# A change to a kernel

A Trainium2 kernel in raw Bass. Each change is traced through the code before it is run; then its result is given, and at the end why.

## The inputs

From the reference program:

~~~python
D_MODEL = 2048
BATCH = 1
SEQ = 256
DEPTH = 2
N_HEADS_MLA = 8
QK_NOPE_DIM = 128
QK_ROPE_DIM = 64
V_HEAD_DIM = 128
Q_LORA_RANK = 512
KV_LORA_RANK = 256
D_MLA = N_HEADS_MLA * V_HEAD_DIM
ROPE_THETA = 10000.0
Q_BLOCK = 128
POOL_WINDOWS = (2, 4, 8, 16)
N_POOL_GROUPS = 4
POOL_GROUP_DIM = 128
D_POOL = N_POOL_GROUPS * POOL_GROUP_DIM
N_CONV_HEADS = 4
CONV_HEAD_DIM = 128
D_CONV = N_CONV_HEADS * CONV_HEAD_DIM
CONV_WIDTH = 3
D_MIX = D_MLA + D_POOL + D_CONV
SPLIT_SIZES = (Q_LORA_RANK, KV_LORA_RANK, QK_ROPE_DIM, D_MLA, D_POOL, D_POOL, D_CONV, D_CONV, D_CONV, D_CONV)
D_IN_PROJ = sum(SPLIT_SIZES)
LN_EPS = 1e-5
RMS_EPS = 1e-6
DEEPNORM_ALPHA = (2 * DEPTH) ** 0.25
DEEPNORM_BETA = (8 * DEPTH) ** -0.25
DEPTH_2 = 1
HEAD_DIM = D_MODEL // 16
FOX_HEADS = 6
SWA_HEADS = 6
SWA_KV_HEADS = 2
MEM_HEADS = 4
MEM_LEN = 256
WINDOW = 128
D_FF = 5632
EPS = 1e-6
NEG_INF = -1e30
FOX_W = FOX_HEADS * HEAD_DIM
SWA_Q_W = SWA_HEADS * HEAD_DIM
MEM_W = MEM_HEADS * HEAD_DIM
def setup_inputs(seed=0):
    out = dict(first_inputs(seed))
    for name, value in second_inputs(seed + 1).items():
        if name != "x":
            out[name + "_2"] = value
    return out
def setup_inputs(seed=0):
    import zlib
    import numpy as np
    out = dict(_drawn_inputs(seed))
    spreads = {}
    factors = {'emb_ln_g': 4.604,
     'emb_ln_b': 4.037,
     'q_norm_g': 8.0,
     'kv_norm_g': 8.0,
     'pool_scale': 3.94,
     'b_out': 18.048,
     'ln_g': 3.582,
     'ln_b': 2.944,
     'ffn1_norm_2': 6.46,
     'mix_norm_2': 6.278,
     'mem_norm_2': 8.0,
     'fox_q_gain_2': 8.0,
     'fox_k_gain_2': 8.0,
     'swa_q_gain_2': 8.0,
     'swa_k_gain_2': 8.0,
     'swa_sinks_2': 31.352,
     'mem_q_gain_2': 8.0,
     'mem_k_gain_2': 8.0,
     'ffn2_norm_2': 7.394}
    for name, (base, spread) in spreads.items():
        noise = np.random.default_rng([zlib.crc32(name.encode()), seed]).standard_normal(out[name].shape)
        drawn = base * np.exp(spread * noise) if base else spread * noise
        out[name] = __import__('jax').numpy.asarray(drawn.astype(out[name].dtype))
    for name, factor in factors.items():
        out[name] = (out[name] * factor).astype(out[name].dtype)
    return out
~~~

## The kernel

This version passes the check below. Parts that the changes do not touch are left out, as marked.

~~~python
from contextlib import ExitStack
import numpy as np
import concourse.bass as bass
from concourse import mybir
F32 = mybir.dt.float32
F32R = mybir.dt.float32r
I32 = mybir.dt.int32
ALU = mybir.AluOpType
ACT = mybir.ActivationFunctionType
AX = mybir.AxisListType
P = 128
D = 2048
S = 256
KT = D // P
TB = S // P
DEPTH = 2
HEADS = 8
ROPE = 64
QLAT, KVLAT = 512, 256
KQ, KKV = QLAT // P, KVLAT // P
GROUPS = 4
WINDOWS = (2, 4, 8, 16)
FOX, SWA, SWA_KV, MEM = 6, 6, 2, 4
SWA_WINDOW = 128
FF = 5632
FT = FF // P
CHUNKS = 2
CT = FT // CHUNKS
HALF = CT // 2
LN_EPS, RMS_EPS = 1e-5, 1e-6
ALPHA = (2 * DEPTH) ** 0.25
MLA_SCALE = (128 + ROPE) ** -0.5
HEAD_SCALE = 128 ** -0.5
NEG = -1e30
FAR = 1e32
INV_2PI = float(1 / (2 * np.pi))
MAGIC = 1.5 * 2.0 ** 23
PI_A = 6.28125
PI_B = float(np.float32(np.round((2 * np.pi - PI_A) * 2 ** 20) / 2 ** 20))
PI_C = float(2 * np.pi - PI_A - PI_B)
PI_IN = float(np.nextafter(np.float32(np.pi), np.float32(0)))
COLUMNS, AT = [], {}
def _column(name, width):
    AT[name] = (sum(w for _, w in COLUMNS), width)
    COLUMNS.append((name, width))
# ... lines 46 to 53 left out
NPAR = sum(w for _, w in COLUMNS)
class Region:
    def __init__(self, name, slabs, pieces, tiles, groups):
        self.name, self.n, self.pieces, self.tiles, self.groups = name, slabs, pieces, tiles, groups
        self.blocks = sum(pieces)
def plan():
    regions = [Region("mem_k", 4, (8, 8), 4, 2), Region("mem_v", 4, (8, 8), TB, 2)]
# ... lines 61 to 66 left out
    for part in (1, 2):
# ... lines 68 to 70 left out
        for c in range(CHUNKS):
            regions += [Region(f"up{part}{c}", 2 * CT, (8, 8), 2 * CT, 2),
                        Region(f"down{part}{c}", 2 * KT, (6, 5), KT, 2)]
    s = t = g = pairs = 0
    used = {}
    for r in regions:
        r.s0, r.t0, r.g0 = s, t, g
        s, t, g = s + r.n, t + r.tiles, g + r.n * r.groups
        r.kind = next((k for n, k in (("up", "tile"), ("down", "down"), ("uq", "uq"), ("uk", "uk"), ("uv", "uv"),
                                      ("pool", "pool"), ("mem_v", "natural"), ("nat", "natural"))
                       if r.name.startswith(n)), "tile")
        r.layer = int(r.name[-1]) if r.name[-1].isdigit() else 0
# ... lines 83 to 88 left out
        used[r.array] = r.a0 + r.n
        r.looped = r.name.startswith(("up", "down"))
        r.first = 4 if r.name in ("up10", "up20") else 0
        if r.looped:
            assert r.s0 % 4 == 0 and r.t0 % 2 == 0
        r.pair0 = pairs
        if r.name.startswith("up"):
# ... lines 96 to 98 left out
REGIONS = plan()
REG = {r.name: r for r in REGIONS}
ORDER = [r.name for r in REGIONS]
SLABS = REGIONS[-1].s0 + REGIONS[-1].n
GROUPS_ALL = REGIONS[-1].g0 + REGIONS[-1].n * REGIONS[-1].groups
RAW = 4
SPLIT = 2
def region_of(s):
    return next(r for r in REGIONS if r.s0 <= s < r.s0 + r.n)
def released(s, piece):
    r = region_of(s)
    at = r.g0 + (s - r.s0) * r.groups
    if r.name[:2] == "uv" or piece == 1:
        return at + r.groups
    return at + {2: 1, 3: 1, 8: 4, 4: 2}[r.groups]
NORMS = ([("mem", False, True), ("emb", True, True)]
         + [(f"ln{layer}", True, layer < DEPTH - 1) for layer in range(DEPTH)]
         + [("ffn1", False, True), ("mix", False, True), ("ffn2", False, True)])
NORM = {}
for _i, (_n, _m, _s) in enumerate(NORMS):
    NORM[_n] = dict(i=_i, mean=_m, split=_s, means=sum(x[1] for x in NORMS[:_i]), splits=sum(x[2] for x in NORMS[:_i]))
MEM_STEPS = {("mem_k", 2): [("square", 0)], ("mem_k", 3): [("headnorm", 0)],
             ("mem_v", 0): [("square", 1)], ("mem_v", 1): [("headnorm", 1)]}
def layer_steps(layer):
    steps = {}
    def put(slot, *step):
        for name, first in (("in_a", 0), ("uq", 16), ("uk", 20), ("uv", 21), ("in_b", 23), ("pool", 47)):
            r = REG[f"{name}{layer}"]
            if first <= slot < first + r.n:
                steps.setdefault((r.name, slot - first), []).append(step)
# ... lines 129 to 145 left out
MLA_ALL = DEPTH * HEADS
FOX0, SWA0, MEM0 = 4, 10, 0
PAIRS = ["mem_q", "mem_q", "fox_k", "fox_q", "fox_k", "fox_q", "fox_k", "fox_q", "swa_k", "swa_q", "swa_q", "swa_q"]
def mix_steps():
    steps = {}
    def put(slot, *step):
        where = ("nat", slot) if slot < 8 else ("heads", slot - 8) if slot < 32 else ("after", slot - 32)
        steps.setdefault(where, []).append(step)
    def head(slot, n):
        put(slot, "scores", MLA_ALL + n)
        put(slot + 1, "turn", MLA_ALL + n)
        put(slot + 2, "mixv", MLA_ALL + n)
# ... lines 158 to 170 left out
def in_order(steps):
    rank = {"mixv": 0, "turn": 1, "silu": 2, "square": 3, "headnorm": 3}
    return {k: sorted(v, key=lambda x: rank.get(x[0], 4)) for k, v in steps.items()}
STEPS = dict(MEM_STEPS)
# ... lines 175 to 177 left out
STEPS = in_order(STEPS)
AFTER = max(k[1] for k in STEPS if k[0] == "after") + 1
def build(nc, t):
    with ExitStack() as ctx:
        cursor = [(nc.sbuf_base + 31) // 32 * 32]
        def at(name, shape, dt, offset=None):
            size = int(np.prod(shape[1:])) * 4
            if offset is None:
                offset = cursor[0]
                cursor[0] += (size + 31) // 32 * 32
            return nc.alloc_sbuf_tensor_at(name, shape, dt, offset=offset)
        raw = at("raw", [P, RAW, 16 * P], F32)
        high = at("high", [P, SPLIT, 16 * P], F32R)
        low = at("low", [P, SPLIT, 16 * P], F32R)
        xs = at("xs", [P, KT, 2 * S], F32R)
        x = at("x", [P, KT, S], F32)
# ... lines 194 to 197 left out
        KB = 1024
# ... lines 199 to 242 left out
        def bank(name, shape):
            return ctx.enter_context(nc.psum_tensor(name, shape, F32))
# ... lines 245 to 249 left out
        def sem(name):
            return ctx.enter_context(nc.semaphore(name))
        loaded = [sem(f"loaded{i}") for i in range(RAW)]
        highs = sem("highs")
        lows_a = sem("lows_a")
        lows_b = sem("lows_b")
# ... lines 256 to 281 left out
        def p_(name, i=0, n=1):
            o, w = AT[name]
            assert i + n <= w
            return par[:, o + i:o + i + n]
        ident = p_("ident", 0, P)
        ones = p_("ones", 0, P)
        def blocks_of(name):
            return p_(name, 0, TB * S).rearrange("p (b s) -> p b s", b=TB)
        upto, causal, dist = blocks_of("upto"), blocks_of("causal"), blocks_of("dist")
        def walk(eng, slot, between, chain=None):
            for name in ORDER:
                r = REG[name]
                between(name)
                if r.looped:
                    first = r.first
                    for k in range(first):
                        slot(r, k, None)
                    runs = (r.n - first) // 4 - 1
                    with eng.Fori(0, runs) as i:
                        if chain:
                            chain.enter(i, r)
                        for k in range(first, first + 4):
                            slot(r, k, i)
                        if chain:
                            chain.leave(runs, r)
                    for k in range(first + 4 * runs, r.n):
                        slot(r, k, None)
                else:
                    for k in range(r.n):
                        slot(r, k, None)
            between("end")
        def val(base, per, i):
            return base if i is None else i * per + base
        def following(r, k, i):
            if i is not None or k + 1 < r.n:
                return r, k + 1, i
            at_ = ORDER.index(r.name) + 1
            return (REG[ORDER[at_]], 0, None) if at_ < len(ORDER) else None
        def free_after(r, k, i, piece):
            if i is not None:
                return val(r.g0 + (k - 2) * r.groups + piece + 1, 4 * r.groups, i)
            s = r.s0 + k - SPLIT
            return released(s, piece) if s >= 0 else None
        def wait_slot_free(eng, r, k, i, piece):
            v = free_after(r, k, i, piece)
            if v is not None:
                eng.wait_ge(products, v)
        def steps_at(r, k, i):
            return STEPS.get((r.name, k), []) if i is None else []
        def after_steps(name):
            return [x for k in range(AFTER) for x in STEPS.get(("after", k), [])] if name == "mixout" else []
        def norms_before(name):
            return {"mem_k": ["mem"], "in_a0": ["emb"], "in_a1": ["ln0"], "up10": ["ln1", "ffn1"],
                    "nat": ["mix"], "up20": ["ffn2"]}.get(name, [])
        def mix_split(name):
            return {"out0": 0, "out1": 1, "mixout": 2}.get(name)
        def tiles_done(r, k, i):
            T = r.t0
            if r.kind == "tile":
                return [(k, 4, r.g0 + 2 * k + 2, 8)]
            if r.kind == "down":
                return [(k // 2, 2, r.g0 + 2 * k + 2, 8)] if k % 2 else []
            at_ = r.g0 + r.groups * k
            if r.kind == "uq":
                return [(3 * k + m, 0, at_ + 1 + m, 0) for m in range(3)]
            if r.kind in ("uk", "pool"):
                return [(m, 0, at_ + 1 + m, 0) for m in range(r.groups)]
            if r.kind == "uv":
                return [(TB * k + m, 0, at_ + 1 + m, 0) for m in range(TB)]
            return [(TB * (k // 4) + m, 0, at_ + 2, 0) for m in range(TB)] if k % 4 == 3 else []
        def natural_dest(r, tile):
            dest = {"mem_v": memv, "nat": v_nat}.get(r.name, v_mla)
            c = tile // TB
            return dest[:, tile % TB, 512 * c:512 * (c + 1)]
# ... lines 356 to 390 left out
        def blocks_seen(kind):
            return [(b, c) for b in range(TB) for c in range(TB) if kind == "mem" or c <= b]
        def pair_of(p):
            if p < 2:
                return memk[:, 2 * p:2 * p + 2, :], "mem_k"
            return feat[:, 2 * (p - 2):2 * (p - 2) + 2, :], PAIRS[p - 2]
        def pair_stored(p):
            return REG["mem_k"].t0 + 2 * p + 2 if p < 2 else REG["heads"].t0 + 2 * (p - 2) + 2
        def flat(a):
            return a.rearrange("p b s -> p (b s)")
        def norm_ready(name):
            return {"ffn1": (normed_t, KT * (NORM["ln1"]["i"] + 1)),
                    "mix": (stored, REG["nat"].t0), "ffn2": (stored, REG["up20"].t0), "mem": (mem_in, 16),
                    "emb": (x_in, 16), "ln0": (stored, REG["in_a1"].t0), "ln1": (stored, REG["up10"].t0)}[name]
        def gate_stored(n):
            layer, m = n // 16, n % 16
            if m < 8:
                return REG[f"in_a{layer}"].t0 + 8 + m + 1
            g, e = (m - 8) // 2, (m - 8) % 2
            return REG[f"in_b{layer}"].t0 + 6 * g + (4 if e == 0 else 6)
        block = ctx.enter_context(nc.Block())
        @block.sync
        def _(eng):
            eng.dma_start(memx[:, :, :], t["mem"]).then_inc(mem_in, 16)
            eng.dma_start(par[:, :], t["par"]).then_inc(par_in, 16)
            eng.dma_start(pos[:, :], t["positions"]).then_inc(pos_in, 16)
            def slot(r, k, i):
                s = r.s0 + k
                if i is not None or s >= RAW:
                    eng.wait_ge(lows_a, val(s - RAW + 1, 4, i))
                    eng.wait_ge(lows_b, val(s - RAW + 1, 4, i))
                eng.dma_start(raw[:, s % RAW, 0:r.blocks * P],
                              t[r.array][val(r.a0 + k, 4, i), :, :]).then_inc(loaded[s % RAW], 16)
                if r.name == "mem_k" and k == 3:
                    eng.dma_start(x[:, :, :], t["x"]).then_inc(x_in, 16)
                    eng.dma_start(wf[:, :], t["wf"]).then_inc(wf_in, 16)
            def between(name):
                if name == "end":
                    eng.wait_ge(stored, REGIONS[-1].t0 + REGIONS[-1].tiles)
                    eng.dma_start(t["out"], x[:, :, :]).then_inc(out_done, 16)
                    eng.wait_ge(out_done, 16)
            walk(eng, slot, between)
        @block.tensor
        def _(eng):
            def product(bank_, hi, lo, moving, start, stop):
                eng.matmul(bank_[:, :], hi, moving, start=start, stop=False)
                return eng.matmul(bank_[:, S:2 * S], lo, moving[:, 0:S], start=False, stop=stop)
            def product_natural(bank_, still, hi, lo, b, start, stop):
                xh, xl = still[:, b * P:(b + 1) * P], still[:, S + b * P:S + (b + 1) * P]
                eng.matmul(bank_[:, :], xh, hi, start=start, stop=False)
                eng.matmul(bank_[:, :], xl, hi, start=False, stop=False)
                return eng.matmul(bank_[:, :], xh, lo, start=False, stop=stop)
            def sum_over_features(out, tiles):
                for n, a in enumerate(tiles):
                    last = eng.matmul(out, ones, a, start=(n == 0), stop=(n == len(tiles) - 1))
                return last
            def slot(r, k, i):
                for step in steps_at(r, k, i):
                    do(*step)
                s = r.s0 + k
                pos_ = s % SPLIT
                def piece_ready(piece):
                    eng.wait_ge((lows_a, lows_b)[piece], val(s + 1, 4, i))
                def bank_free(tile, per):
                    if r.t0 + tile >= 2:
                        eng.wait_ge(stored, val(r.t0 + tile - 1, per, i))
                    return acc[(r.t0 + tile) % 2]
                def hl(b):
                    b += (8 - r.pieces[0]) * (b >= r.pieces[0])
                    return high[:, pos_, b * P:(b + 1) * P], low[:, pos_, b * P:(b + 1) * P]
                if r.kind == "tile":
                    a = bank_free(k, 4)
                    for b in range(KT):
                        if b % 8 == 0:
                            piece_ready(b // 8)
                        if k == 0 and mix_split(r.name) is not None and b % 4 == 0:
                            eng.wait_ge(mix_l, 4 * mix_split(r.name) + b // 4 + 1)
                        if k == 0 and norms_before(r.name):
                            eng.wait_ge(split_l, KT * NORM[norms_before(r.name)[-1]]["splits"] + b + 1)
                        last = product(a, *hl(b), xs[:, b, :], b == 0, b == KT - 1)
                        if b % 8 == 7:
                            last.then_inc(products, 1)
                elif r.kind == "down":
                    half = k % 2
                    eng.wait_ge(hidden_done, r.hidden0 + HALF * (half + 1))
                    a = bank_free(k // 2, 2) if not half else acc[(r.t0 + k // 2) % 2]
                    for b in range(HALF):
                        if b in (0, r.pieces[0]):
                            piece_ready(int(b > 0))
                        last = product(a, *hl(b), hidden[:, HALF * half + b, :], half == 0 and b == 0,
                                       half == 1 and b == HALF - 1)
                        if b in (r.pieces[0] - 1, HALF - 1):
                            last.then_inc(products, 1)
                elif r.kind in ("uq", "uk"):
                    eng.wait_ge(lat_ready, r.layer + 1)
                    per, src = (KQ, 0) if r.kind == "uq" else (KKV, KQ)
                    for m in range(r.groups):
                        a = bank_free(k * r.groups + m, 0)
                        for b in range(per):
                            if m * per + b in (0, r.pieces[0]):
                                piece_ready(int(m * per + b > 0))
                            last = product(a, *hl(m * per + b), lats[:, src + b, :], b == 0, b == per - 1)
                        last.then_inc(products, 1)
                elif r.kind == "pool":
                    piece_ready(0)
                    piece_ready(1)
                    for g in range(GROUPS):
                        a = bank_free(g, 0)
                        eng.wait_ge(pool_ready, GROUPS * r.layer + g + 1)
                        product(a, *hl(g), pooled[:, g, :], True, True).then_inc(products, 1)
                elif r.kind == "uv":
                    piece_ready(0)
                    piece_ready(1)
                    for b in range(TB):
                        a = bank_free(TB * k + b, 0)
                        for c in range(KKV):
                            w = slice(c * 8 * P, c * 8 * P + 512)
                            last = product_natural(a, lats[:, KQ + c, :], high[:, pos_, w], low[:, pos_, w], b,
                                                   c == 0, c == KKV - 1)
                        last.then_inc(products, 1)
                else:
                    if k == 0 and norms_before(r.name):
                        eng.wait_ge(split_l, KT * (NORM[norms_before(r.name)[-1]]["splits"] + 1))
                    for piece in range(2):
                        piece_ready(piece)
                        for b in range(TB):
                            tile = TB * (k // 4) + b
                            a = bank_free(tile, 0) if k % 4 == 0 and piece == 0 else acc[(r.t0 + tile) % 2]
                            for c in range(2 * piece, 2 * piece + 2):
                                w = slice(c * 512, (c + 1) * 512)
                                kt = 4 * (k % 4) + c
                                last = product_natural(a, xs[:, kt, :], high[:, pos_, w], low[:, pos_, w], b,
                                                       kt == 0, kt == KT - 1)
                        last.then_inc(products, 1)
            def do(kind, *a):
                if kind == "lat_scale":
                    eng.wait_ge(lat_sq_done, a[0] + 1)
                    sum_over_features(sums[:, 0:S], [lat_sq[:, n, :] for n in range(KQ)])
                    sum_over_features(sums[:, S:2 * S], [lat_sq[:, n, :] for n in range(KQ, KQ + KKV)])\
                        .then_inc(lat_sums, 1)
                elif kind == "headnorm":
                    p = a[0]
                    eng.wait_ge(pair_sq, p + 1)
                    if p:
                        eng.wait_ge(pair_var, p)
                    if p == 2:
                        eng.wait_ge(decay_done, FOX)
                    eng.matmul(sums[:, :], ones, scale_a[:, :], start=True, stop=True).then_inc(pair_sum, 1)
                elif kind == "forget":
                    eng.wait_ge(split_l, KT * (NORM["mix"]["splits"] + 1))
                    eng.wait_ge(wf_split, 1)
                    for b in range(TB):
                        out_ = sums[:, 8 * b:8 * b + FOX]
                        for kt in range(KT):
                            xh, xl = xs[:, kt, b * P:(b + 1) * P], xs[:, kt, S + b * P:S + (b + 1) * P]
                            eng.matmul(out_, xh, wfh[:, kt, :], start=(kt == 0), stop=False)
                            eng.matmul(out_, xl, wfh[:, kt, :], start=False, stop=False)
                            last = eng.matmul(out_, xh, wfl[:, kt, :], start=False, stop=(kt == KT - 1))
                    last.then_inc(logits, 1)
                elif kind == "decay":
                    h = a[0]
                    eng.wait_ge(logf, 1)
                    if h == 0:
                        for b in range(TB):
                            for c in range(TB):
                                last = eng.matmul(sums[:, 8 * b:8 * b + FOX], upto[:, c, b * P:(b + 1) * P],
                                                  fz[:, 0, c, :], start=(c == 0), stop=(c == TB - 1))
                        last.then_inc(cum_sum, 1)
                        eng.wait_ge(cum_done, 1)
                    else:
                        eng.wait_ge(decay_done, h)
                    for c in range(TB):
                        last = eng.matmul(sums[:, 0:S], lf_rows[:, h, c, :], upto[:, c, :],
                                          start=(c == 0), stop=(c == TB - 1))
                    last.then_inc(decay_sum, 1)
                elif kind == "scores":
                    n = a[0]
                    what, h, qk, _, _ = head_spec(n)
                    if n >= 2:
                        eng.wait_ge(shifted, n - 1)
                    if what == "mla":
                        layer = n // HEADS
                        eng.wait_ge(stored, REG[f"in_b{layer}"].t0)
                        eng.wait_ge(roped, 2 * layer + 2)
                    else:
                        eng.wait_ge(stored, REG["heads"].t0)
                        p = {"mem": h // 2, "fox": 3 + 2 * (h // 2), "swa": 9 + h // 2}[what]
                        eng.wait_ge(pair_done, 2 + p + 1)
                    for b in range(TB):
                        for m, (qc, kc) in enumerate(qk):
                            last = eng.matmul(score[n % 2][:, b, :], qc[:, b * P:(b + 1) * P], kc,
                                              start=(m == 0), stop=(m == len(qk) - 1))
                    last.then_inc(scores_done, 1)
                elif kind == "turn":
                    n = a[0]
                    eng.wait_ge(probs, 2 * n + 2)
                    if n:
                        eng.wait_ge(turned_s, n)
                    for b, c in blocks_seen(head_spec(n)[0]):
                        last = eng.transpose(turn_ps[:, c, b * P:(b + 1) * P], prob[:, n % 2, b, c * P:(c + 1) * P], ident)
                    last.then_inc(turns, 1)
                elif kind == "mixv":
                    n = a[0]
                    what, _, _, v, _ = head_spec(n)
                    eng.wait_ge(turned_s, n + 1)
                    if n:
                        eng.wait_ge(head_out, n)
                    o_ = 0 if what == "mem" else P
                    eng.matmul(head_ps[:, 0:S], v[0], turned[:, 0, :], start=True, stop=False)
                    eng.matmul(head_ps[:, o_:S], v[1], turned[:, 1, o_:S], start=False, stop=True).then_inc(mixed, 1)
            def norm(name):
                c = NORM[name]
                if c["mean"]:
                    eng.wait_ge(*norm_ready(name))
                    if name == "emb":
                        eng.wait_ge(pair_var, 2)
                    sum_over_features(sums[:, 0:S], [x[:, kt, :] for kt in range(KT)]).then_inc(mean_sum, 1)
                for kt in range(KT):
                    if kt % 4 == 0:
                        eng.wait_ge(squares, 4 * c["i"] + kt // 4 + 1)
                    last = eng.matmul(sums[:, S:2 * S], ones, square[:, kt, :], start=(kt == 0), stop=(kt == KT - 1))
                last.then_inc(sumsq, 1)
            def between(name):
                if name == "mem_k":
                    eng.wait_ge(par_in, 16)
                for step in after_steps(name):
                    do(*step)
                for n in norms_before(name):
                    norm(n)
            walk(eng, slot, between)
        @block.scalar
        def _(eng):
            def split_high(r, k, i):
                s = r.s0 + k
                eng.wait_ge(loaded[s % RAW], val(16 * (s // RAW + 1), 16, i))
                for piece, n in enumerate(r.pieces):
                    wait_slot_free(eng, r, k, i, piece)
                    at_ = piece * r.pieces[0] * P
                    eng.activation(high[:, s % SPLIT, piece * 8 * P:(8 * piece + n) * P],
                                   raw[:, s % RAW, at_:at_ + n * P], ACT.Copy).then_inc(highs, 1)
            def slot(r, k, i):
                nxt = following(r, k, i)
                if nxt:
                    split_high(*nxt)
                for step in steps_at(r, k, i):
                    do(*step)
                for tile, per, prod_, pper in tiles_done(r, k, i):
                    T = r.t0 + tile
                    eng.wait_ge(products, val(prod_, pper, i))
                    if r.kind in ("natural", "uv"):
                        eng.activation(natural_dest(r, tile)[:, 0:S], acc[T % 2][:, 0:S], ACT.Copy)\
                            .then_inc(low_ready, 1)
                        continue
                    if T >= 2:
                        eng.wait_ge(stored, val(T - 1, per, i))
                    eng.activation(lowsum[:, T % 2, :], acc[T % 2][:, S:2 * S], ACT.Copy,
                                   scale=0.5 if r.kind == "down" else 1.0).then_inc(low_ready, 1)
                    if r.name[:2] == "up" and k % 2 == 0:
                        pair = r.pair0 + k // 2
                        eng.wait_ge(stored, val(T + 1, per, i))
                        if i is not None or pair:
                            eng.wait_ge(hidden_done, val(pair, 2, i))
                        eng.activation(silu_g[:, :], gate[:, :], ACT.Silu).then_inc(silu_done, 1)
            def do(kind, *a):
                if kind == "lat_square":
                    eng.wait_ge(stored, REG[f"in_a{a[0]}"].t0 + KQ + KKV)
                    eng.activation(lat_sq[:, :, :], lat[:, 0:KQ + KKV, :], ACT.Square).then_inc(lat_sq_done, 1)
                elif kind == "lat_scale":
                    eng.wait_ge(lat_var, a[0] + 1)
                    eng.activation(scale_b[:, :], scale_a[:, :], ACT.Sqrt).then_inc(lat_root, 1)
                elif kind == "silu":
                    n, dest = a
                    eng.wait_ge(stored, gate_stored(n))
                    if n:
                        eng.wait_ge(gated, n)
                    eng.activation(up[:, :], mix[:, dest, :], ACT.Exp, scale=-1.0).then_inc(gate_exp, 1)
                elif kind == "square":
                    p = a[0]
                    eng.wait_ge(stored, pair_stored(p))
                    if p:
                        eng.wait_ge(pair_done, p)
                    eng.activation(scale_a[:, :], flat(pair_of(p)[0]), ACT.Square).then_inc(pair_sq, 1)
                elif kind == "headnorm":
                    p = a[0]
                    eng.wait_ge(pair_var, p + 1)
                    eng.activation(scale_a[:, :], scale_b[:, :], ACT.Ln).then_inc(pair_ln, 1)
                    eng.wait_ge(pair_ln, p + 1)
                    eng.activation(scale_a[:, :], scale_a[:, :], ACT.Exp, scale=-0.5).then_inc(pair_exp, 1)
                elif kind == "forget":
                    eng.wait_ge(logit_in, 1)
                    eng.activation(fz[:, 2, :, :], fz[:, 1, :, :], ACT.Exp).then_inc(soft_exp, 1)
                    eng.wait_ge(soft_exp, 1)
                    eng.activation(fz[:, 3, :, :], fz[:, 2, :, :], ACT.Ln, bias=1.0).then_inc(soft_ln, 1)
                elif kind == "scores":
                    n = a[0]
                    what, h, _, _, _ = head_spec(n)
                    eng.wait_ge(negmax, n + 1)
                    for b in range(TB):
                        eng.activation(prob[:, n % 2, b, :], prob[:, n % 2, b, :], ACT.Exp,
                                       bias=stat[:, n % 2, b:b + 1], accum_out=stat[:, n % 2, 2 + b:3 + b])\
                            .then_inc(exps, 1)
                    if what == "swa":
                        eng.activation(stat[:, n % 2, 4:6], stat[:, n % 2, 0:2], ACT.Exp, bias=p_("sinks", h))\
                            .then_inc(sink_exp, 1)
                elif kind == "turn":
                    n = a[0]
                    eng.wait_ge(turns, n + 1)
                    if n:
                        eng.wait_ge(mixed, n)
                    if head_spec(n)[0] == "mem":
                        eng.activation(flat(turned[:, :, :]), flat(turn_ps[:, :, :]), ACT.Copy).then_inc(turned_s, 1)
                    else:
                        eng.activation(turned[:, 0, :], turn_ps[:, 0, :], ACT.Copy)
                        eng.activation(turned[:, 1, P:S], turn_ps[:, 1, P:S], ACT.Copy).then_inc(turned_s, 1)
            def norm(name):
                c = NORM[name]
                src = memx if name == "mem" else normed if c["mean"] else x
                y = x if c["mean"] else normed
                if not c["mean"]:
                    eng.wait_ge(*norm_ready(name))
                for n in range(4):
                    if c["mean"]:
                        eng.wait_ge(centered, 4 * c["means"] + n + 1)
                    eng.activation(square[:, 4 * n:4 * n + 4, :], src[:, 4 * n:4 * n + 4, :], ACT.Square)\
                        .then_inc(squares, 1)
                eng.wait_ge(variance, c["i"] + 1)
                eng.activation(scale_b[:, 0:S], scale_a[:, 0:S], ACT.Sqrt).then_inc(root, 1)
                if c["split"]:
                    for kt in range(KT):
                        eng.wait_ge(normed_t, KT * c["i"] + kt + 1)
                        eng.activation(xs[:, kt, 0:S], y[:, kt, :], ACT.Copy).then_inc(split_h, 1)
            def between(name):
                if name == "mem_k":
                    eng.wait_ge(par_in, 16)
                    split_high(REG[name], 0, None)
                    eng.wait_ge(angles, 1)
                    eng.activation(sin[:, :], ang[:, 0, :], ACT.Sin)
                    eng.activation(cos[:, :], ang[:, 1, :], ACT.Sin).then_inc(tables, 1)
                for step in after_steps(name):
                    do(*step)
                if mix_split(name) is not None:
                    n = mix_split(name)
                    if n < DEPTH:
                        eng.wait_ge(head_out, HEADS * (n + 1))
                        eng.wait_ge(mix_final, n + 1)
                    else:
                        eng.wait_ge(head_out, MLA_ALL + FOX + SWA + MEM)
                    eng.wait_ge(products, REG[name].g0)
                    for c in range(4):
                        eng.activation(xs[:, 4 * c:4 * c + 4, 0:S], mix[:, 4 * c:4 * c + 4, :], ACT.Copy)\
                            .then_inc(mix_h, 1)
                for n in norms_before(name):
                    norm(n)
            walk(eng, slot, between)
        @block.vector
        def _(eng):
            chain = Chain(eng, dve_order)
            step_ = chain.step
            def split_low(r, k, i):
                s = r.s0 + k
                w = slice(8 * P, (8 + r.pieces[1]) * P)
                eng.wait_ge(highs, val(2 * s + 2, 8, i))
                eng.tensor_tensor(low[:, s % SPLIT, w], raw[:, s % RAW, r.pieces[0] * P:r.blocks * P], high[:, s % SPLIT, w].bitcast(F32),
                                  ALU.subtract).then_inc(lows_b, 1)
            def slot(r, k, i):
                nxt = following(r, k, i)
                if nxt:
                    split_low(*nxt)
                for step in steps_at(r, k, i):
                    do(*step)
                for tile, per, prod_, pper in tiles_done(r, k, i):
                    store(r, k, i, tile, per)
            def store(r, k, i, tile, per):
                T = r.t0 + tile
                first, second = acc[T % 2][:, 0:S], lowsum[:, T % 2, :]
                eng.wait_ge(low_ready, val(T + 1, per, i))
                def done(ins, and_wait=False):
                    ins.then_inc(stored, 1)
                    if and_wait:
                        eng.wait_ge(stored, val(T + 1, per, i))
                if r.kind in ("natural", "uv"):
                    done(eng.tensor_copy(natural_dest(r, tile)[:, S:2 * S], acc[T % 2][:, S:2 * S]))
                elif r.name[:2] == "up":
                    if k % 2 == 0:
                        done(eng.tensor_tensor(gate[:, :], first, second, ALU.add))
                        return
                    hid = val(k // 2, 2, i)
                    done(eng.tensor_tensor(up[:, :], first, second, ALU.add), True)
                    eng.wait_ge(silu_done, val(r.pair0 + k // 2 + 1, 2, i))
                    step_(eng.tensor_tensor(hidden[:, hid, 0:S], silu_g[:, :], up[:, :], ALU.mult))
                    step_(eng.tensor_tensor(prod[:, :], silu_g[:, :], up[:, :], ALU.mult))
                    eng.tensor_tensor(hidden[:, hid, S:2 * S], prod[:, :], hidden[:, hid, 0:S].bitcast(F32),
                                      ALU.subtract).then_inc(hidden_done, 1)
                    eng.wait_ge(hidden_done, val(r.pair0 + k // 2 + 1, 2, i))
                elif r.kind == "down":
                    xt = x[:, val(tile, per, i), :]
                    step_(eng.scalar_tensor_tensor(out=xt, in0=first, scalar=0.5, in1=xt, op0=ALU.mult, op1=ALU.add))
                    done(eng.tensor_tensor(xt, xt, second, ALU.add))
                elif r.name[:3] == "out":
                    xt = x[:, tile, :]
                    step_(eng.scalar_tensor_tensor(out=xt, in0=xt, scalar=ALPHA, in1=first, op0=ALU.mult, op1=ALU.add))
                    done(eng.scalar_tensor_tensor(out=xt, in0=second, scalar=p_("b_out", KT * r.layer + tile), in1=xt,
                                                  op0=ALU.add, op1=ALU.add))
                elif r.name == "mixout":
                    xt = x[:, tile, :]
                    step_(eng.tensor_tensor(xt, first, xt, ALU.add))
                    done(eng.tensor_tensor(xt, xt, second, ALU.add))
                elif r.kind == "pool":
                    done(eng.tensor_tensor(gate[:, :], first, second, ALU.add), True)
                    ins = eng.scalar_tensor_tensor(out=mix[:, 8 + tile, :], in0=gate[:, :],
                                                   scalar=p_("pool_s", GROUPS * r.layer + tile),
                                                   in1=mix[:, 8 + tile, :], op0=ALU.mult, op1=ALU.mult)
                    if tile == GROUPS - 1:
                        ins.then_inc(mix_final, 1)
                    else:
                        step_(ins)
                else:
                    done(eng.tensor_tensor(tile_dest(r, tile), first, second, ALU.add))
            def rotate(x1, x2, c, s_, tmp, out1, out2, last):
                step_(eng.tensor_tensor(tmp[0], x1, c, ALU.mult))
                step_(eng.tensor_tensor(tmp[1], x2, s_, ALU.mult))
                step_(eng.tensor_tensor(tmp[2], x2, c, ALU.mult))
                step_(eng.tensor_tensor(tmp[3], x1, s_, ALU.mult))
                step_(eng.tensor_tensor(out1, tmp[0], tmp[1], ALU.subtract))
                eng.tensor_tensor(out2, tmp[2], tmp[3], ALU.add).then_inc(roped, 1)
                eng.wait_ge(roped, last)
            def do(kind, *a):
                if kind == "lat_scale":
                    layer = a[0]
                    eng.wait_ge(lat_sums, layer + 1)
                    step_(eng.tensor_scalar(scale_a[:, 0:S], sums[:, 0:S], 1.0 / QLAT, RMS_EPS, ALU.mult, ALU.add))
                    eng.tensor_scalar(scale_a[:, S:2 * S], sums[:, S:2 * S], 1.0 / KVLAT, RMS_EPS, ALU.mult, ALU.add)\
                        .then_inc(lat_var, 1)
                    eng.wait_ge(lat_root, layer + 1)
                    step_(eng.reciprocal(scale_a[:, :], scale_b[:, :]))
                    for n in range(KQ + KKV):
                        g, o_ = (p_("q_g", KQ * layer + n), 0) if n < KQ else (p_("kv_g", KKV * layer + n - KQ), S)
                        step_(eng.scalar_tensor_tensor(out=lat[:, n, :], in0=lat[:, n, :], scalar=g,
                                                       in1=scale_a[:, o_:o_ + S], op0=ALU.mult, op1=ALU.mult))
                elif kind == "lat_split":
                    n = KQ + KKV
                    step_(eng.tensor_copy(lats[:, :, 0:S], lat[:, 0:n, :]))
                    eng.tensor_tensor(lats[:, :, S:2 * S], lat[:, 0:n, :], lats[:, :, 0:S].bitcast(F32), ALU.subtract)\
                        .then_inc(lat_ready, 1)
                elif kind == "rope_k":
                    layer = a[0]
                    eng.wait_ge(tables, 1)
                    eng.wait_ge(stored, REG[f"in_a{layer}"].t0 + 8)
                    rotate(lat[:, 6, :], lat[:, 7, :], cos[:, :], sin[:, :], [rope_u[:, n, :] for n in range(4)],
                           kr[:, 0, :], kr[:, 1, :], 2 * layer + 1)
                elif kind == "rope_q":
                    layer = a[0]
                    wide = [tt[:, :].unsqueeze(1).to_broadcast([P, 2, S]) for tt in (cos, sin)]
                    eng.wait_ge(stored, REG[f"uk{layer}"].t0)
                    rotate(q[:, 8:10, :], q[:, 10:12, :], *wide, [rope_t[:, n, :, :] for n in range(4)],
                           q[:, 8:10, :], q[:, 10:12, :], 2 * layer + 2)
                elif kind == "silu":
                    n, dest = a
                    eng.wait_ge(gate_exp, n + 1)
                    step_(eng.tensor_scalar(prod[:, :], up[:, :], 1.0, None, ALU.add))
                    step_(eng.reciprocal(gate[:, :], prod[:, :]))
                    eng.tensor_tensor(mix[:, dest, :], mix[:, dest, :], gate[:, :], ALU.mult).then_inc(gated, 1)
                    eng.wait_ge(gated, n + 1)
                elif kind == "conv":
                    layer, g = a
                    def tap(w):
                        return p_("conv", (3 * layer + w) * GROUPS + g)
                    eng.wait_ge(stored, REG[f"in_b{layer}"].t0 + 6 * g + 3)
                    u, y = branch[:, 4, :], branch[:, 5, :]
                    step_(eng.tensor_tensor(u, branch[:, 0, :], branch[:, 1, :], ALU.mult))
                    step_(eng.tensor_scalar(y, u, tap(2), None, ALU.mult))
                    for back in (1, 2):
                        step_(eng.scalar_tensor_tensor(out=y[:, back:S], in0=u[:, 0:S - back], scalar=tap(2 - back),
                                                       in1=y[:, back:S], op0=ALU.mult, op1=ALU.add))
                    step_(eng.tensor_tensor(y, y, branch[:, 2, :], ALU.mult))
                    step_(eng.tensor_tensor(mix[:, 12 + g, :], mix[:, 12 + g, :], y, ALU.mult))
                elif kind == "pool":
                    layer, g = a
                    w = WINDOWS[g]
                    src = branch[:, 3, :]
                    eng.wait_ge(stored, REG[f"in_b{layer}"].t0 + 6 * g + 5)
                    cur, back, n = src, 1, 0
                    while back < w:
                        nxt = branch[:, 6 + n % 2, :]
                        step_(eng.tensor_tensor(nxt[:, back:S], cur[:, back:S], cur[:, 0:S - back], ALU.add))
                        step_(eng.tensor_copy(nxt[:, 0:back], cur[:, 0:back]))
                        cur, back, n = nxt, back * 2, n + 1
                    y = branch[:, 6 + n % 2, :]
                    step_(eng.scalar_tensor_tensor(out=y[:, w:S], in0=cur[:, w:S], scalar=1.0 / w, in1=src[:, w:S],
# ... lines 880 to 1015 left out
            def between(name):
                if name == "mem_k":
                    split_low(REG[name], 0, None)
                    rope_angles()
                    for g in ("fox_q", "swa_q", "mem_q"):
                        step_(eng.tensor_scalar(p_(g), p_(g), HEAD_SCALE, None, ALU.mult))
                    step_(eng.tensor_scalar(neg_sink[:, :], p_("sinks", 0, SWA), -1.0, None, ALU.mult))
                if name == "in_a0":
                    eng.wait_ge(wf_in, 16)
                    flat_h = wfh[:, :, :].rearrange("p k f -> p (k f)")
                    step_(eng.tensor_copy(flat_h, wf[:, :]))
                    eng.tensor_tensor(wfl[:, :, :].rearrange("p k f -> p (k f)"), wf[:, :], flat_h.bitcast(F32),
                                      ALU.subtract).then_inc(wf_split, 1)
                for step in after_steps(name):
                    do(*step)
                if mix_split(name) is not None:
                    n = mix_split(name)
                    for c in range(4):
                        eng.wait_ge(mix_h, 4 * n + c + 1)
                        w = slice(4 * c, 4 * c + 4)
                        eng.tensor_tensor(xs[:, w, S:2 * S], mix[:, w, :], xs[:, w, 0:S].bitcast(F32), ALU.subtract)\
                            .then_inc(mix_l, 1)
                for n in norms_before(name):
                    norm(n)
            walk(eng, slot, between, chain)
        @block.gpsimd
        def _(eng):
            def split_low(r, k, i):
                s = r.s0 + k
                w = slice(0, r.pieces[0] * P)
                eng.wait_ge(highs, val(2 * s + 1, 8, i))
                eng.tensor_tensor(low[:, s % SPLIT, w], raw[:, s % RAW, w], high[:, s % SPLIT, w].bitcast(F32),
                                  ALU.subtract).then_inc(lows_a, 1)
            def slot(r, k, i):
                nxt = following(r, k, i)
                if nxt:
                    split_low(*nxt)
            def between(name):
                if name == "mem_k":
                    split_low(REG[name], 0, None)
                for n in norms_before(name):
                    c = NORM[n]
                    y = x if c["mean"] else normed
                    for kt in range(KT if c["split"] else 0):
                        eng.wait_ge(split_h, KT * c["splits"] + kt + 1)
                        eng.tensor_tensor(xs[:, kt, S:2 * S], y[:, kt, :], xs[:, kt, 0:S].bitcast(F32), ALU.subtract)\
                            .then_inc(split_l, 1)
            walk(eng, slot, between)
class Chain:
    def __init__(self, eng, sem):
        self.eng, self.sem, self.n, self.i, self.per = eng, sem, 0, None, 0
    def enter(self, i, r):
        self.i, self.per, self.start = i, 4 if r.kind == "tile" else 2, self.n
    def leave(self, runs, r):
        assert self.n - self.start == self.per, (r.name, self.n - self.start)
        self.n, self.i = self.start + runs * self.per, None
    def step(self, ins):
        ins.then_inc(self.sem, 1)
        self.n += 1
        self.eng.wait_ge(self.sem, self.n if self.i is None else self.i * self.per + self.n)
def _tiles(w, columns=None):
    w = w if columns is None else w[:, columns]
    k, n = w.shape
    return np.ascontiguousarray(w.reshape(k // P, P, n // P, P).transpose(2, 1, 0, 3)).reshape(n // P, P, k)
def _rows(w, per, width):
    k, n = w.shape
    a = w.reshape(k // P // per, per, P, n // width, width).transpose(3, 0, 2, 1, 4)
    return np.ascontiguousarray(a).reshape(-1, P, per * width)
def _cols(v):
    return np.asarray(v).reshape(-1, P).T
def _all(v):
    return np.broadcast_to(np.asarray(v).reshape(1, -1), (P, np.size(v)))
def layout(inp):
# ... lines 1089 to 1109 left out
    for part in ("1", "2"):
        up = np.stack([_tiles(a[f"ffn{part}_{n}_2"][0]) for n in ("gate", "up")], 1)
        out["w_up" + part] = up.reshape(2 * FT, P, D)
        down = a[f"ffn{part}_down_2"][0].reshape(CHUNKS, 2, HALF, P, KT, P).transpose(0, 4, 1, 3, 2, 5)
        out["w_down" + part] = np.ascontiguousarray(down).reshape(CHUNKS * KT * 2, P, HALF * P)
    w = a["w_in_2"][0]
    cuts = np.cumsum([0, FOX * P, FOX * P, FOX * P, FOX, SWA * P, SWA_KV * P, SWA_KV * P, MEM * P])
# ... lines 1117 to 1149 left out
def kernel(**inputs):
    import concourse.bacc as bacc
    from concourse.bass_utils import run_bass_kernel_spmd
    arrays = layout(inputs)
    nc = bacc.Bacc("TRN2", target_bir_lowering=False, num_devices=1, dynamic_dma_scratch_size=1024)
    t = {n: nc.dram_tensor(n + "_dram", v.shape, mybir.dt.from_np(v.dtype), kind="ExternalInput").ap()
         for n, v in arrays.items()}
    t["out"] = nc.dram_tensor("out_dram", (P, KT, S), F32, kind="ExternalOutput").ap()
    build(nc, t)
    r = run_bass_kernel_spmd(nc, [{n + "_dram": v for n, v in arrays.items()}], core_ids=[0])
    out = np.asarray(r.results[0]["out_dram"])
    return np.ascontiguousarray(out.transpose(2, 1, 0)).reshape(1, S, D)
~~~

## The check

Each version is built for the chip and then run in the instruction-level simulator with its race detector on. The run must end, and the outputs must be finite and agree with the reference within bounds. A version can fail by a data race, a semaphore race, a deadlock, NaN or inf, wrong values, a read of memory that it has not written, or a refusal by the build. The simulator fills memory that was never written with NaN and refuses most reads of bytes that still belong to an earlier tile.

## Change 1, to the kernel above

~~~diff
--- before.py
+++ after.py
@@ -620,20 +620,23 @@
             walk(eng, slot, between)
         @block.scalar
         def _(eng):
-            def split_high(r, k, i):
+            def split_high(piece, r, k, i):
                 s = r.s0 + k
+                n, at_ = r.pieces[piece], piece * r.pieces[0] * P
                 eng.wait_ge(loaded[s % RAW], val(16 * (s // RAW + 1), 16, i))
-                for piece, n in enumerate(r.pieces):
-                    wait_slot_free(eng, r, k, i, piece)
-                    at_ = piece * r.pieces[0] * P
-                    eng.activation(high[:, s % SPLIT, piece * 8 * P:(8 * piece + n) * P],
-                                   raw[:, s % RAW, at_:at_ + n * P], ACT.Copy).then_inc(highs, 1)
+                wait_slot_free(eng, r, k, i, piece)
+                eng.activation(high[:, s % SPLIT, piece * 8 * P:(8 * piece + n) * P],
+                               raw[:, s % RAW, at_:at_ + n * P], ACT.Copy).then_inc(highs, 1)
             def slot(r, k, i):
                 nxt = following(r, k, i)
                 if nxt:
-                    split_high(*nxt)
+                    split_high(1, *nxt)
                 for step in steps_at(r, k, i):
                     do(*step)
+                nxt = nxt and following(*nxt)
+                early = r.kind in ("tile", "down", "natural")
+                if nxt and early:
+                    split_high(0, *nxt)
                 for tile, per, prod_, pper in tiles_done(r, k, i):
                     T = r.t0 + tile
                     eng.wait_ge(products, val(prod_, pper, i))
@@ -651,6 +654,8 @@
                         if i is not None or pair:
                             eng.wait_ge(hidden_done, val(pair, 2, i))
                         eng.activation(silu_g[:, :], gate[:, :], ACT.Silu).then_inc(silu_done, 1)
+                if nxt and not early:
+                    split_high(0, *nxt)
             def do(kind, *a):
                 if kind == "lat_square":
                     eng.wait_ge(stored, REG[f"in_a{a[0]}"].t0 + KQ + KKV)
@@ -722,7 +727,9 @@
             def between(name):
                 if name == "mem_k":
                     eng.wait_ge(par_in, 16)
-                    split_high(REG[name], 0, None)
+                    split_high(0, REG[name], 0, None)
+                    split_high(1, REG[name], 0, None)
+                    split_high(0, REG[name], 1, None)
                     eng.wait_ge(angles, 1)
                     eng.activation(sin[:, :], ang[:, 0, :], ACT.Sin)
                     eng.activation(cos[:, :], ang[:, 1, :], ACT.Sin).then_inc(tables, 1)
~~~

### Trace

1. The diff, in order.
 - `split_high` takes a `piece` and does one ACT copy into `high[:, s % SPLIT, ...]`, with one `highs` increment. It keeps its waits on `loaded` and `products`.
 - `slot` calls `split_high(1, *nxt)` for slab s+1 at the top. It then advances `nxt` to slab s+2 and calls `split_high(0, *nxt)`, before the tile loop for kinds tile, down and natural.
 - For the other kinds (uq, uk, uv, pool) that call comes after the tile loop.
 - `between("mem_k")` issues slab 0 piece 0, slab 0 piece 1 and slab 1 piece 0.

2. Are the `highs` values still those the readers expect? GpSimd waits `val(2 * s + 1, 8, i)` for piece 0, and VectorE waits `val(2 * s + 2, 8, i)` for piece 1.
 - New issue order: the prologue gives (0,0)=1, (0,1)=2, (1,0)=3. Slot 0 gives (1,1)=4, (2,0)=5. Slot 1 gives (2,1)=6, (3,0)=7.
 - In general, piece 0 of s is increment 2s+1 and piece 1 is 2s+2.
 - Only ScalarE increments `highs`, and the Trainium skill gives ScalarE a strict FIFO queue. Each count therefore names one copy, as both readers require.

3. Is every copy issued exactly once across loop edges? up10 has n=44 and first=4, so `runs` = 40//4-1 = 9.
 - Unrolled slot 3 issues piece 1 of slab 4 and piece 0 of slab 5, both with i=None.
 - Trip 0, slots 4 to 7, issues piece 1 of slabs 5 to 8 and piece 0 of slabs 6 to 9. Trip 4 adds 16 to each: piece 1 of 21 to 24, piece 0 of 22 to 25.
 - Trip 8 ends with piece 1 of 40 and piece 0 of 41. Peeled slot 40 issues piece 1 of 41 and piece 0 of 42.
 - With first=0, the previous region's last two slots issue piece 0 of slabs 0 and 1, and loop slot 0 begins with piece 1 of slab 1. There is no gap and no duplicate.
 - At the very end, `nxt and following(*nxt)` gives None in the second-to-last slot. In the last slot `nxt` is already None, so both guards skip.

4. Do the register-valued waits hold for the new k=first+5 inside a loop?
 - `following` returns `r, k + 1, i` whenever i is set, so two applications give k+2 under the same i. `s % RAW` and `s % SPLIT` do not depend on i, because a trip advances four slabs.
 - For up10, k=9, i=0: `(k - 2) * r.groups + piece + 1` = 15 above g0. Slab 7 piece 0 is its fifteenth group. At i=8 the value is 79: slab 39, piece 0.
 - `loaded` waits `16 * (s // RAW + 1)` plus 16 per trip, which is slab 9's load at i=0 and moves by one use of that raw slot per trip. A trip's four slabs keep the quotient aligned.
 - Piece 1 of k=first+1 with first=0, i=0 gives g0-2+2 = g0: everything before the region is finished.

5. Can a copy overwrite a `high` piece still being read? Slab s+2 shares its slot with slab s.
 - In tile kind, PE increments `products` at b=7 after reading blocks 0 to 7, and piece 0 waits for exactly that group.
 - In down kind, increments fall at b=5 and b=10. Piece 0 occupies columns 0:6P and piece 1 starts at 8P, so the first group releases the front half.
 - In natural kind, `last.then_inc(products, 1)` sits outside `for b in range(TB)`, so both row blocks have read columns 0:8P by then.
 - For uv, `released` waits for all groups. uk waits 4 groups of 2 blocks. For uq, the first group covers 4 blocks; its `pieces` tuple is in left-out lines, but the release value itself is unaltered.
 - The other reader of piece 0 is GpSimd's subtraction. PE waits for `lows_a` at s+1 before piece 0's products, so that read is finished too. `low` is overwritten only after the corresponding new `highs`, hence after the same release.

6. Is `raw` loaded before the earlier read, and can the load be blocked by it? Load s+2 needs `lows_a` and `lows_b` of at least s-1, that is slab s-2 split. Both copies of slab s-2 precede ScalarE's slot s, and their consumers run in slots up to s-3. No cycle arises. In the prologue, load 1 has no slot wait, and `free_after` for slab 1 sees s=-1 and returns None.

7. The early placement makes ScalarE wait in slot s for PE's piece 0 of slab s, before evacuating slab s. Does PE need anything ScalarE issues later?
 - Tile kind: PE needs `lows_a` at s+1, from `highs` 2s+1, which ScalarE issued in slot s-2.
 - Its bank needs tile T-2 stored; ScalarE's `low_ready` for that came in an earlier slot. VectorE's store of T-2 may need `silu_done`, also issued in an earlier even slot.
 - PE's steps precede its products; ScalarE's steps of the same slot precede the new call. `xs` splits for k=0 are issued in ScalarE's `between`, before that slot.
 - Piece 0 does not wait for `lows_b`, except in uv and pool, which are late kinds.

8. Down and natural need the same question.
 - Down slab 0 needs `hidden_done` at hidden0+11, produced from silu copies issued in the up region. Its bank needs earlier tiles, whose `low_ready` precedes it. An odd slab continues in the bank already owned.
 - Natural takes banks only at k%4==0, from preceding tiles evacuated in prior slots. It evacuates at k%4==3, where the early copy waits only for piece 0's group and PE proceeds to piece 1 unaided: piece 1 of slab s was copied in slot s-1.

9. Late kinds: would an early wait have mattered, and is the late one safe?
 - Pool's third group needs its bank stored from the first tile, so releasing after 2 groups plus evacuation is satisfied. uk's first 4 groups likewise require ScalarE's `low_ready` inside the tile loop.
 - Both calls come after that loop, whose last wait covers every group of the slab. The release is already met there.

10. Does the separate piece 1 starve VectorE? In slot s it waits for `highs` 2(s+1)+2. ScalarE issues piece 1 of s+1 first in slot s, after `released(s-1, 1)`, which PE reaches from work already supplied. In `between("mem_k")`, VectorE's slab 0 split needs 2, issued before ScalarE waits on `angles`, so `rope_angles` can be reached.

11. Layout and step schedules are partly left out, but the diff changes no allocation and no step order. The riskiest new access is piece 0 of s+2 overwriting `high` in slot s; `wait_slot_free(eng, r, k, i, piece)` closes it with the exact product count. The circular wait is closed by placing the late kinds after evacuation. No fault was found, so the forecast is that the version passes.

Verdict before the run: it passes the check (chance of passing: 94 in 100).

### Result

The version passed the check.

## Why change 1 passed

A near version deadlocked:

~~~text
DeadlockException: Deadlock detected!
simulate(): machine quiescent with 46 timeline(s) still parked — deadlock:
  core 0 I-11181: parked on SemWait { wait: SyncWait { sync_type: semaphore, id: 107, ant_name: Some("products"), wait_mode: sem_ge_imm, wait_value: Some(64), wait_reg: None }, receive_overhead_ns: 8 }
  core 0 I-14620: parked on SemWait { wait: SyncWait { sync_type: semaphore, id: 108, ant_name: Some("low_ready"), wait_mode: sem_ge_imm, wait_value: Some(35), wait_reg: None }, receive_overhead_ns: 7 }
[cut]
~~~

From that version to this one:

~~~diff
--- before.py
+++ after.py
@@ -635,5 +635,6 @@
                     do(*step)
                 nxt = nxt and following(*nxt)
-                if nxt:
+                early = r.kind in ("tile", "down", "natural")
+                if nxt and early:
                     split_high(0, *nxt)
                 for tile, per, prod_, pper in tiles_done(r, k, i):
@@ -654,4 +655,6 @@
                             eng.wait_ge(hidden_done, val(pair, 2, i))
                         eng.activation(silu_g[:, :], gate[:, :], ACT.Silu).then_inc(silu_done, 1)
+                if nxt and not early:
+                    split_high(0, *nxt)
             def do(kind, *a):
                 if kind == "lat_square":
~~~

The easiest place to break is the `uk` slab: eight product groups, two accumulator banks. Its piece 0 is released only at `at + 4`, because `released` maps `8: 4`. PE's third group calls `bank_free`, which needs the first `uk` tile stored. That store needs `low_ready`, which ScalarE issues in its tile loop.

The near version called `split_high(0, *nxt)` before that loop for every kind. The message fits layer 0, taking region sizes from the slot starts in `layer_steps` and from `released`, since `plan` is partly left out. Groups before `uk0` are 8 + 8 + 32 + 12 = 60, so its release is 64. Tiles before it are 4 + 2 + 16 + 12 = 34, so its first store waits for `low_ready` 35. Those are the two parked values. PE, likely stopped on `stored` 35, leaves `products` at 62.

`early = r.kind in ("tile", "down", "natural")` and `if nxt and not early:` move the `uk` call after the evacuation. The loop's own waits have then covered all eight groups, so the release is already met. Early kinds stay safe: their piece 0 release needs only a PE group that no evacuation of the same slab gates. The rule comes from the code; the message confirms it.

On a chip. No chip run of this version is shown, and a pass in the simulator leaves that open.

The trace in hindsight. Steps 7 to 9 decided it; step 9 named the mechanism, "uk's first 4 groups likewise require ScalarE's `low_ready` inside the tile loop", and the near run bears this out. 

Step 9 did not separate the late kinds: only `uk` must be late on the printed lines. Pool's release is two groups and `uv`'s is two, each within two banks, while `uq`'s is one; early calls for these are not run alone. Step 5 rested on unseen `pieces` for `uq`, and step 11 on unseen layout and step schedules. The pass settles those doubts for the simulator.

To carry over. When a prefetch that waits on a consumer's progress moves ahead of the same engine's evacuation, count for each region kind how many product groups its release needs against the accumulator banks that can fill without that evacuation.
